# A change to a kernel

A Trainium2 kernel in raw Bass. Each change is traced through the code before it is run; then its result is given, and at the end why.

## The inputs

From the reference program:

~~~python
D_MODEL = 1024
BATCH = 1
SEQ = 256
DEPTH = 4
DEC_BATCH = 8
DEC_SEQ = 1
PAST_LEN = 1024
PAGE_SIZE = 128
N_MIXERS = 3
N_LAYERS_NSA = (DEPTH + 2) // 3
N_LAYERS_HGRN = (DEPTH + 1) // 3
N_LAYERS_SSD = DEPTH // 3
ADA_CHUNKS = 6
NORM_EPS = 1e-6
D_FF = 4 * D_MODEL
NSA_HEADS = 16
NSA_HEAD_DIM = D_MODEL // NSA_HEADS
NSA_KV_HEADS = 4
NSA_GROUP = NSA_HEADS // NSA_KV_HEADS
CMP_STRIDE = 16
CMP_LEN = 2 * CMP_STRIDE
CMP_HIDDEN = 2 * NSA_HEAD_DIM
SEL_BLOCK = 64
SEL_TOP_N = 16
WINDOW = 512
WIN_Q_BLOCK = 128
SEL_Q_BLOCK = 16
NSA_Q_W = NSA_HEADS * NSA_HEAD_DIM
NSA_KV_W = NSA_KV_HEADS * NSA_HEAD_DIM
NSA_IN_W = NSA_Q_W + 6 * NSA_KV_W + 3 * NSA_HEADS
REL_BUCKETS = 32
REL_MAX_DIST = 128
HG_EXPAND = 128
HG_HEADS = D_MODEL // HG_EXPAND
HG_DK = HG_EXPAND
HG_DV = D_MODEL // HG_HEADS
HG_CHUNK = 64
HG_IN_W = 2 * HG_HEADS * HG_DK + 2 * HG_HEADS * HG_DV
SSD_D_INNER = 2 * D_MODEL
SSD_HEAD_DIM = 64
SSD_HEADS = SSD_D_INNER // SSD_HEAD_DIM
SSD_GROUPS = 8
~~~

The reference program's inputs, by name, type and shape:

~~~text
x_prompt: float32 [1, 256, 1024]
x_sample: float32 [8, 1, 1024]
cache_nsa_kv: float32 [2, 80, 128, 4, 4, 64]
cache_nsa_win: float32 [2, 8, 512, 2, 4, 64]
state_hgrn: float32 [1, 8, 8, 128, 128]
state_ssd: float32 [1, 8, 32, 64, 128]
state_ssd_conv: float32 [1, 8, 3, 4096]
page_table: int32 [8, 8]
c_prompt: float32 [1, 1024]
c_sample: float32 [8, 1024]
rel_bias: float32 [32, 16]
hgrn_lower_bounds: float32 [4, 1024]
w_ada: float32 [4, 1024, 6144]
b_ada: float32 [4, 6144]
norm_gains: float32 [4, 4, 1024]
w_mlp_in: float32 [4, 1024, 4096]
w_mlp_out: float32 [4, 4096, 1024]
nsa_w_in: float32 [2, 1024, 2608]
nsa_cmp_pos: float32 [2, 2, 32, 64]
nsa_cmp_w1: float32 [2, 2, 2048, 128]
nsa_cmp_w2: float32 [2, 2, 128, 64]
nsa_w_out: float32 [2, 1024, 1024]
hg_w_in: float32 [1, 1024, 4096]
hg_norm: float32 [1, 128]
hg_w_out: float32 [1, 1024, 1024]
ssd_w_in: float32 [1, 1024, 6176]
ssd_conv_w: float32 [1, 4, 4096]
ssd_conv_b: float32 [1, 4096]
ssd_dt_bias: float32 [1, 32]
ssd_a_log: float32 [1, 32]
ssd_d: float32 [1, 32]
ssd_norm: float32 [1, 2048]
ssd_w_out: float32 [1, 2048, 1024]
~~~

## The kernel

This version passes the check below. Parts that the changes do not touch are left out, as marked.

~~~python
import math
from contextlib import ExitStack
import numpy as np
import concourse.bass as bass
from concourse import mybir
F32 = mybir.dt.float32
I32 = mybir.dt.int32
ALU = mybir.AluOpType
ACT = mybir.ActivationFunctionType
AX = mybir.AxisListType
D = 1024
DT = D // 128
# ... lines 13 to 57 left out
def _constants():
# ... lines 59 to 70 left out
    put("causal_mul", np.concatenate([t >= s, np.ones((128, 128)), t >= s], 1))
# ... lines 72 to 100 left out
    def on(self, instruction, by=1, times=1):
# ... lines 102 to 116 left out
def hybrid_trunk(nc, a, outs, consts, stop=None):
    (y_p, y_s, kv_p, kv_s, win_p, win_s, hg_p, hg_s, ssd_p, ssd_s, conv_p, conv_s) = outs
    ctx = ExitStack()
    with ctx:
# ... lines 121 to 138 left out
        ones = sb("ones", [128, 256])
# ... lines 140 to 144 left out
        PS = ctx.enter_context(nc.psum_tensor("PS", [128, 8, 512], F32))
# ... lines 146 to 186 left out
        dve_step = signal("dve_step")
# ... lines 188 to 206 left out
        class NormSignals:
            def __init__(self, n):
# ... lines 209 to 213 left out
                self.x_squared = signal(f"x_squared{n}")
                self.x_summed = signal(f"x_summed{n}")
# ... lines 216 to 221 left out
        def end_stage():
            for s in signals:
                s.close()
        def cols_of(w, k0=0):
            v = w[k0 * 128:(k0 + 8) * 128, :].rearrange("(k p) n -> p k n", p=128)
            return lambda k, i: v[:, :, bass.ds((k + 4 * i) * UC, UC)]
        def mlp_out_unit(w):
            v = w.rearrange("(g k p) n -> g p k n", g=4, p=128)
            return lambda k, i: v[k % 4, :, :, bass.ds((k // 4 + i) * UC, UC)]
        def ssd_out_unit(w):
            v = w.rearrange("(g k p) n -> g p k n", g=2, p=128)
            return lambda k, i: v[k % 2, :, :, (k // 2) * UC:(k // 2 + 1) * UC]
        units = []
        def group(n, source, loops=False):
            units.extend((source, k, loops) for k in range(n))
        FIRST = (("in", 0), ("in", 1), ("ada", 4), ("ada", 5), ("in", 2), ("ada", 6), ("ada", 7), ("in", 3), ("ada", 8),
                 ("ada", 9), ("in", 4), ("ada", 10), ("ada", 11))
        first_sources = {"in": cols_of(a["nsa_w_in"][0]), "ada": cols_of(a["w_ada"][0])}
        units.extend((first_sources["ada"], k, False) for k in range(4))
        for l in range(DEPTH):
            if l == 0:
                units.extend((first_sources[kind], k, False) for kind, k in FIRST)
                group(2, cols_of(a["nsa_w_out"][0]))
            elif l % 3 == 0:
                group(5, cols_of(a["nsa_w_in"][l // 3]))
                group(2, cols_of(a["nsa_w_out"][l // 3]))
            elif l % 3 == 1:
                group(8, cols_of(a["hg_w_in"][0]))
                group(2, cols_of(a["hg_w_out"][0]))
            else:
                units.extend((cols_of(a["ssd_w_in"][0]), k, False) for k in (*range(4, 12), *range(4)))
                group(4, ssd_out_unit(a["ssd_w_out"][0]))
            group(8, cols_of(a["w_mlp_in"][l]), True)
            group(8, mlp_out_unit(a["w_mlp_out"][l]), True)
        st = {"issued": 0, "used": 0}
        def issue(sp, upto):
            upto = min(upto, len(units))
            while st["issued"] < upto:
                u = st["issued"]
                source, k, loops = units[u]
                n = 0
                while loops and u + 4 * (n + 1) <= upto and units[u + 4 * n + 3][0] is source:
                    n += 1
                if n >= 2 and u >= SLOTS:
                    with sp.Fori(0, n) as i:
                        for j in range(4):
                            sp.wait_ge(w_used.sem, u + j - SLOTS + 1 + 4 * i)
                            w_loaded[(u + j) % SLOTS].on(
                                sp.dma_start(ring[:, (u + j) % SLOTS, :, :], source(k + j, i)), 16, n)
                    st["issued"] += 4 * n
                else:
                    if u >= SLOTS:
                        sp.wait_ge(w_used.sem, u - SLOTS + 1)
                    w_loaded[u % SLOTS].on(sp.dma_start(ring[:, u % SLOTS, :, :], source(k, 0)), 16)
                    st["issued"] += 1
        def stream(sp, end):
            issue(sp, end + SLOTS)
        def unit(pe, u, i=0):
            pe.wait_ge(w_loaded[u % SLOTS].sem, 16 * (u // SLOTS + 1) + 16 * i)
            return ring[:, u % SLOTS, :, :]
        bias_skew = arena[:, 20912:25008].rearrange("p (i h n) -> p i h n", i=2, h=HEADS)
        def ada_product(pe, w, bank):
            for k in range(8):
                for m in range(4):
                    ins = nc.tensor.matmul(PS[32 * m:32 * m + 32, bank, 0:128], cT[:, k, :],
                                           w[:, k, m * 128:(m + 1) * 128], start=k == 0, stop=k == 7)
            return ins
        def ada_bias(l, bank, i, first, turn):
            dst = mod[:, l % 2, bass.ds(i * turn + first, 4), :]
            bias = par[:, bass.ds(i * turn + (128 + l * 48 + first), 4)]
            src = PS[:, bank, 0:128].rearrange("p (m c) -> p m c", c=32)[:, :, 0:C]
            return nc.vector.tensor_tensor(dst, src, bc(bias, 2, C), ALU.add)
        mT_flat = mT[:, :, :].rearrange("p t n -> p (t n)")
        hT_flat = hT[:, :, :].rearrange("p t n -> p (t n)")
        sq = arena[:, AW - DT * T:AW].rearrange("p (t n) -> p t n", t=DT)
        def load_norm_table():
            nc.scalar.preload_act_table_set("natural_log_exp_and_others")
        def take_m(s, t, ps):
            s.m_squared.on(nc.scalar.activation(sq[:, t, :], ps, ACT.Square))
            s.m_moved.on(nc.scalar.activation(mT[:, t, :], ps, ACT.Copy))
# ... lines 302 to 308 stand in the diff
            summed.on(ins)
        def sum_m(pe, s, t, bank):
            pe.wait_ge(s.m_squared.sem, s.m_squared.at(t + 1))
            ins = nc.tensor.matmul(PS[:, bank, 0:T], ones[:, 0:128], sq[:, t, :], start=t == 0, stop=t == DT - 1)
            if t == DT - 1:
                s.m_summed.on(ins)
        def rms_act(act, summed, done, bank):
            step = stepper(act, act_step)
            act.wait_ge(summed.sem, summed.at(1))
            step(nc.scalar.activation(rstd[:, :], PS[:, bank, 0:T], ACT.Ln, bias=eps[:, :], scale=1.0 / D))
            done.on(nc.scalar.activation(rstd[:, :], rstd[:, :], ACT.Exp, scale=-0.5))
        def post_dve(v, s, l, which, moved=None):
            step = stepper(v, dve_step)
            md = mod[:, l % 2]
            part = 3 * (which // 2) + 2
            step(nc.vector.tensor_tensor(coef_post[:, :, :], md[:, part * DT:(part + 1) * DT, :],
                                         bc(gain(l, which), 2, C), ALU.mult))
            for t, ready, k in moved or [(t, s.m_moved, 5 + t) for t in range(DT)]:
                v.wait_ge(ready.sem, ready.at(k))
                nc.vector.tensor_scalar_mul(mT[:, t, 0:SEQ], mT[:, t, 0:SEQ], coef_post[:, t, 0:1])
            step(nc.vector.tensor_tensor(mT[:, :, SEQ:T], mT[:, :, SEQ:T], coef_post[:, :, 1:C], ALU.mult))
            v.wait_ge(s.m_rstd.sem, s.m_rstd.at(1))
            def scale(p):
                m = mT[:, 2 * p:2 * p + 2, :]
                dve_step.on(nc.vector.tensor_tensor(m, m, bc(rstd[:, :], 1, 2), ALU.mult))
            first = dve_step.given
            scale(0)
            for p in range(4):
                if p < 3:
                    scale(p + 1)
                v.wait_ge(dve_step.sem, dve_step.at(first + p + 1))
                x = xT[:, 2 * p:2 * p + 2, :]
                s.x_done.on(nc.vector.tensor_tensor(x, x, mT[:, 2 * p:2 * p + 2, :], ALU.add))
        def pre_dve(v, s, l, which, after_post, early=None):
            step = stepper(v, dve_step)
            md = mod[:, l % 2]
            part = 3 * (which // 2)
            shift = md[:, part * DT:(part + 1) * DT, :]
            step(nc.vector.tensor_scalar_add(coef_pre[:, :, :], md[:, (part + 1) * DT:(part + 2) * DT, :], 1.0))
            step(nc.vector.tensor_tensor(coef_pre[:, :, :], coef_pre[:, :, :], bc(gain(l, which), 2, C), ALU.mult))
            if after_post:
                v.wait_ge(s.x_done.sem, s.x_done.at(4))
            samples = hT[:, :, SEQ:T]
            step(nc.vector.tensor_tensor(samples, xT[:, :, SEQ:T], coef_pre[:, :, 1:C], ALU.mult))
            if early:
                early(v)
            v.wait_ge(s.x_rstd.sem, s.x_rstd.at(1))
            def scale(p):
                s.x_scaled.on(nc.vector.tensor_tensor(hT[:, 2 * p:2 * p + 2, 0:SEQ], xT[:, 2 * p:2 * p + 2, 0:SEQ],
                                                      bc(rstd[:, 0:SEQ], 1, 2), ALU.mult))
            scale(0)
            step(nc.vector.tensor_tensor(samples, samples, bc(rstd[:, SEQ:T], 1, DT), ALU.mult))
            scale(1)
            s.h_sample.on(nc.vector.tensor_tensor(samples, samples, shift[:, :, 1:C], ALU.add))
            scale(2)
            scale(3)
            v.wait_ge(s.x_scaled.sem, s.x_scaled.at(4))
            for t in (6, 7):
                s.h_dve.on(nc.vector.tensor_scalar(hT[:, t, 0:SEQ], hT[:, t, 0:SEQ], coef_pre[:, t, 0:1],
                                                   shift[:, t, 0:1], ALU.mult, ALU.add))
        def pre_act(act, s, l, which, bank, after_post):
            for p in range(4):
                if after_post:
                    act.wait_ge(s.x_done.sem, s.x_done.at(p + 1))
                s.x_squared.on(nc.scalar.activation(sq[:, 2 * p, :], xT[:, 2 * p, :], ACT.Square))
                s.x_squared.on(nc.scalar.activation(sq[:, 2 * p + 1, :], xT[:, 2 * p + 1, :], ACT.Square))
            rms_act(act, s.x_summed, s.x_rstd, bank)
            shift = mod[:, l % 2, 3 * (which // 2) * DT:(3 * (which // 2) + 1) * DT, :]
            for t in range(6):
                if t % 2 == 0:
                    act.wait_ge(s.x_scaled.sem, s.x_scaled.at(t // 2 + 1))
                s.h_act.on(nc.scalar.activation(hT[:, t, 0:SEQ], hT[:, t, 0:SEQ], ACT.Identity,
                                                bias=shift[:, t, 0:1], scale=coef_pre[:, t, 0:1]))
        def wait_h(pe, s, k):
            if k == 0:
                pe.wait_ge(s.h_sample.sem, s.h_sample.at(1))
            if k < 6:
                pe.wait_ge(s.h_act.sem, s.h_act.at(k + 1))
            else:
                pe.wait_ge(s.h_dve.sem, s.h_dve.at(k - 5))
        def mlp_parts(l, h, s):
# ... lines 390 to 434 left out
            def pe_part(pe):
                def first_region(i, p):
                    return {1: 0, 7: 1, 5: 3, 6: 5, 4: 2, 2: 6, 3: 7}[i], p * HALF, p == 0, p == 1
                def second_region(i, p):
                    bank, at = {(1, 0): (0, 0), (1, 1): (0, 1), (7, 0): (1, 0), (7, 1): (1, 1), (5, 0): (3, 0),
                                (5, 1): (3, 1), (6, 0): (5, 0), (6, 1): (5, 1), (4, 0): (6, 0), (4, 1): (6, 1),
                                (2, 0): (6, 2), (2, 1): (7, 0), (3, 0): (7, 1), (3, 1): (7, 2)}[i, p]
                    return bank, at * HALF, at == 0, (i, p) in ((1, 1), (7, 1), (5, 1), (6, 1), (2, 0), (3, 1))
                def multiply(n, i):
# ... lines 444 to 448 left out
                    for p in range(2):
                        if n < 8:
                            bank, at, opens, closes = first_region(i, p)
                        else:
                            bank, at, opens, closes = second_region(i, p)
                            opens, closes = opens and n % 4 == 0, closes and n % 4 == 3
                        for k in range(4):
                            if n == 0 and i == 1 and p == 0:
                                wait_h(pe, h, k)
                            ins = nc.tensor.matmul(PS[:, bank, at:at + HALF], lhs[:, k, p * 128:(p + 1) * 128], rhs[:, k, :],
# ... lines 459 to 471 left out
                def sum_half(i, tiles, last=False):
                    for t in tiles:
                        ins = nc.tensor.matmul(PS[:, 2, 0:T], ones[:, 0:128], sq[:, 4 * i + t, :], start=i == 0 and t == 2,
# ... lines 475 to 522 left out
            def both(bank, at=0):
                return PS[:, bank, at * HALF:(at + 2) * HALF].rearrange("p (a n) -> p a n", a=2)
# ... lines 525 to 711 left out
        def page_numbers(sp, at, engine=mybir.EngineType.SP):
# ... lines 713 to 719 left out
        def pages(sp, L, items, engine=mybir.EngineType.SP):
# ... lines 721 to 756 left out
        def sample_columns(bank, w, k):
            for x in range(4):
                ins = nc.tensor.matmul(PS[32 * x:32 * x + NB, bank, 0:128], hT[:, k, SEQ:T],
# ... lines 760 to 976 left out
        def stage_nsa_compress(l):
# ... lines 978 to 1034 left out
            with nc.Block() as block:
# ... lines 1036 to 1057 left out
                def _(pe):
                    def position(r):
                        pe.wait_ge(cmp_weighted.sem, cmp_weighted.at(16 * r))
                        aux_ready.on(nc.tensor.matmul(PS[:, 3, r:r + 1], pos_terms[r], ones[:, 0:1], start=True, stop=True))
# ... lines 1062 to 1229 left out
                            ins = nc.scalar.activation(hid[:, 0:m], PS[:, n % 2, 0:m], ACT.Gelu_apprx_tanh,
                                                       bias=p["pos"][:, r:r + 1])
                        given.on(ins)
                    compressed(act, len(order) - 1)
            end_stage()
        def sample_places(l):
            p = nsa_places()
            P = Place(p["sample_end"])
            d = {"V": P(PAGES, 4, 2, KV * HD), "KT": P(2, 4, 512)}
            P = Place(P.at - 2 * 4 * 512)
            d["S"] = P(1602)
            d["PT"] = P(13, 128)
            d["osb"] = P(512)
            m = mT[:, :, :].rearrange("p t n -> p (t n)")
            d["oh"] = m[0:32, 0:1090]
            d["relb16"] = m[0:32, 1090:1106]
            d["relb"] = m[0:32, 1106:1234]
            d["misc"] = m[:, 1234:1298]
            d["gr"] = m[:, 1298:1301]
            d["gtmp"] = m[:, 1302:1350].rearrange("p (a h) -> p a h", a=3)
            d["new"] = m[:, 1350:1606].rearrange("p (a n) -> p a n", a=2)
            d["pn"] = m[0:NB, 1606:1862]
            d["imp"] = m[:, 1862:1926]
            d["slots"] = [ring[:, (st["used"] + 2 + i) % SLOTS, :, :].rearrange("p k n -> p (k n)") for i in range(SLOTS)]
            d["K"] = [x.rearrange("p (c j n) -> p c j n", c=4, j=4) for x in d["slots"]]
            d["vw"] = [x.rearrange("p (j c b n) -> p j c b n", j=2, c=4, b=2) for x in d["slots"][0:2]]
            return d
        k_chunks = [(0, 2), (1, 2), (0, 0), (1, 0), (0, 1), (1, 1)]
        def key_pages(sp, l, x):
            s, bank = k_chunks[x]
            K = sample_places(l)["K"][x % 4]
            pages(sp, l // 3, [(2 * c + s, 4 * bank + j, 2, K[:, c, j, :], k_loaded[x % 4])
                               for c in range(4) for j in range(4)])
        def stage_nsa_prompt(l):
            L = l // 3
            d = sample_places(l)
            p = nsa_places()
            P = p["rest"]
            kv, gates = p["kv"], p["gates"]
            near, bcmp = prompt_bias(p)
            later = P(2, HEADS - GRP, 128)
            S = P(3, GRP, 2, 256)
            Sc = P(3, GRP, 16)
            small = P(3, 3, GRP * 3)
            PT = P(GRP, 4, 128)
            PTc = P(GRP, 128)
            groups = [(k, i) for k in range(KV) for i in range(2)]
            cmul = con("cmp_mul").rearrange("p (i n) -> p i n", i=2)
            view = lambda n, j: small[:, n % 3, j, :].rearrange("p (g r) -> p g r", g=GRP)
            with nc.Block() as block:
                @block.sync
                def _(sp):
                    bias_far.on(sp.dma_start(later, bias_mats[:, :, GRP:, :]), 16)
                    o0 = NARROW_AT["past"][0]
                    loaded2.on(sp.dma_start(d["oh"], consts[1][:, o0:o0 + 1090]), 16)
                    loaded2.on(sp.dma_start(d["relb16"], a["rel_bias"]), 16)
                    for x in range(2):
                        for c in range(4):
                            src = a["cache_nsa_win"][L, 2 * c + x, :, 0].rearrange("(i p) k d -> p i (k d)", p=128)
                            k_loaded[x].on(sp.dma_start(d["K"][x][:, c], src), 16)
                @block.tensor
                def _(pe):
                    def scores(n):
                        k, i = groups[n]
                        rows, nk, at = slice(64 * (k % 2), 64 * (k % 2) + 64), 128 * (i + 1), k // 2
                        if n:
                            pe.wait_ge(scores_taken.sem, scores_taken.at(n))
                        other = slice(64 - 64 * (k % 2), 128 - 64 * (k % 2))
                        for g in range(GRP):
                            o = slice(256 * (g % 2), 256 * (g % 2) + nk)
                            nc.tensor.matmul(PS[:, g // 2, o], p["qT"][rows, at, g, i * 128:(i + 1) * 128],
                                             p["kT_sel"][rows, at, 0:nk], start=True, stop=True)
                            nc.tensor.matmul(PS[:, 2 + g // 2, o], p["qS"][at][g][other, i * 128:(i + 1) * 128],
                                             p["kT_win"][other, at, 0:nk], start=True, stop=True)
                        for g in range(GRP):
                            ins = nc.tensor.matmul(PS[:, 4, g * 16:g * 16 + N_CMP_P],
                                                   p["qT"][rows, at, g, i * 128:(i + 1) * 128],
                                                   p["kc_p"][rows, at, :], start=True, stop=True)
                        scores_ready.on(ins)
                    def turn(n):
# ... lines 1310 to 1315 stand in the diff
                            if g == 0:
                                for h in range(GRP):
                                    ins = nc.tensor.transpose(PS[0:N_CMP_P, 5 + x % 2, h * 128:(h + 1) * 128],
                                                              Sc[:, n % 3, h, 0:N_CMP_P], ident)
                            else:
                                for r in range(2):
                                    for kt in range(i + 1):
                                        ins = nc.tensor.transpose(
                                            PS[:, 5 + x % 2, (2 * r + kt) * 128:(2 * r + kt + 1) * 128],
                                            S[:, n % 3, g - 1, r, kt * 128:(kt + 1) * 128], ident)
                            pt_ready.on(ins)
                    def output(n):
                        k, i = groups[n]
                        if n:
                            pe.wait_ge(out_taken.sem, out_taken.at(n))
                        for half in range(2):
                            pair = [(2 * half + x, PS[64 * x:64 * x + 64, 7, half * 128:128 + half * 128]) for x in range(2)]
                            if half == 0:
                                pe.wait_ge(pt_taken.sem, pt_taken.at(5 * n + 1))
                            for g, o in pair:
                                nc.tensor.matmul(o, p["vc_p"][0:N_CMP_P, k * HD:(k + 1) * HD], PTc[0:N_CMP_P, g, :],
                                                 start=True, stop=False)
                            pe.wait_ge(pt_taken.sem, pt_taken.at(5 * n + 2 * half + 3))
                            for r in range(2):
                                for kt in range(i + 1):
                                    c0 = (768, 1280)[r] + k * HD
                                    for g, o in pair:
                                        ins = nc.tensor.matmul(o, kv[:, kt, c0:c0 + HD], PT[:, g, 2 * r + kt, :],
                                                               start=False, stop=r == 1 and kt == i)
                        out_ready.on(ins)
                    scores(0)
                    scores(1)
                    for n in range(len(groups)):
                        if n + 2 < len(groups):
                            scores(n + 2)
                        turn(n)
                        output(n)
                @block.vector
                def _(v):
                    step = stepper(v, dve_step)
                    v.wait_ge(bias_near.sem, bias_near.at(0))
                    def logits(n):
                        k, i = groups[n]
                        if n == 2:
                            v.wait_ge(bias_far.sem, bias_far.at(16))
                        b = n % 3
                        v.wait_ge(scores_ready.sem, scores_ready.at(n + 1))
                        if n >= 3:
                            v.wait_ge(pt_ready.sem, pt_ready.at(5 * (n - 2)))
                        for kt in range(i + 1):
                            src = PS[:, 0:4, :].rearrange("p (r x) (e n) -> p r (x e) n", r=2, e=2)[:, :, :, kt * 128:(kt + 1) * 128]
                            m = later[:, i - kt, 4 * k - 4:4 * k, :] if k else near[:, i - kt]
                            nc.vector.tensor_tensor(S[:, b, :, :, kt * 128:(kt + 1) * 128].rearrange("p g r n -> p r g n"), src,
                                                    bc(m, 1, 2), ALU.add)
                        src = PS[:, 4, 0:64].rearrange("p (g n) -> p g n", g=GRP)[:, :, 0:N_CMP_P]
                        step(nc.vector.tensor_tensor(Sc[:, b, :, 0:N_CMP_P], src, bcmp[:, i, 4 * k:4 * k + 4, :], ALU.add))
                        v.sem_inc(scores_taken.sem, 1)
                        scores_taken.given += 1
                        nk = 128 * (i + 1)
                        mx = view(n, 0)
                        nc.vector.tensor_reduce(mx[:, :, 1:3], S[:, b, :, :, 0:nk], AX.X, ALU.max)
                        step(nc.vector.tensor_reduce(mx[:, :, 0:1], Sc[:, b, :, 0:N_CMP_P], AX.X, ALU.max))
                        max_ready.on(nc.vector.tensor_scalar_mul(small[:, b, 0, :], small[:, b, 0, :], -1.0))
                    logits(0)
                    logits(1)
                    for n, (k, i) in enumerate(groups):
                        b, nk = n % 3, 128 * (i + 1)
                        sums, fac = view(n, 1), view(n, 2)
                        v.wait_ge(exp_ready.sem, exp_ready.at(n + 1))
                        c = Sc[:, b, :, 0:N_CMP_P]
                        step(nc.vector.tensor_tensor(c, c, bc(cmul[:, i], 1, GRP), ALU.mult))
                        step(nc.vector.tensor_reduce(sums[:, :, 0:1], c, AX.X, ALU.add))
                        step(nc.vector.tensor_scalar_max(small[:, b, 1, :], small[:, b, 1, :], 1e-30))
                        step(nc.vector.reciprocal(small[:, b, 1, :], small[:, b, 1, :]))
                        gt = gates[:, i, :].rearrange("p (r k g) -> p k g r", r=3, k=KV)[:, k]
                        step(nc.vector.tensor_tensor(fac, sums, gt, ALU.mult))
                        probs_ready.on(nc.vector.tensor_tensor(c, c, fac[:, :, 0:1].broadcast_to([128, GRP, N_CMP_P]),
                                                               ALU.mult))
                        for g in range(GRP):
                            s = S[:, b, g, :, 0:nk]
                            probs_ready.on(nc.vector.tensor_tensor(s, s, bc(fac[:, g, 1:3], 2, nk), ALU.mult))
                        if n + 2 < len(groups):
# ... lines 1398 to 1443 left out
        def stage_nsa_sample(l):
# ... lines 1445 to 1460 left out
            with nc.Block() as block:
# ... lines 1462 to 1481 left out
                def _(pe):
# ... lines 1483 to 1486 left out
                    for bank, c0, n in ((3, 1024, 66), (2, 512, 512), (0, 0, 512), (1, 512, 512)):
                        nc.tensor.matmul(PS[:, bank, 0:n], d["relb"], d["oh"][:, c0:c0 + n], start=True, stop=False)
# ... lines 1489 to 1495 left out
                    def turn(i):
# ... lines 1497 to 1499 left out
                        if at == 0:
                            s, bank = chunks[x]
# ... lines 1502 to 1510 left out
                    def scores(i):
                        x, at = divmod(i, 2)
                        s, bank = chunks[x]
                        pe.wait_ge(pt_taken.sem, pt_taken.at(2 * i + 2))
                        pe.wait_ge(pt_taken2.sem, pt_taken2.at(2 * i + 2))
                        for c in range(4):
                            ins = nc.tensor.matmul(PS[32 * c:32 * c + 32, bank, :], p["qpad"][:, 2 * c + s, at, :],
# ... lines 1518 to 1828 left out
        def mixer_hgrn(l, h_signals):
# ... lines 1830 to 1856 left out
            ahead = 2
# ... lines 1858 to 1897 left out
            def dve_part(v):
# ... lines 1899 to 1910 left out
                for h in range(HG_H):
                    ins = nc.vector.tensor_tensor_scan(cum[:, h, :], ones[:, :], E[:, h, :], 0.0, ALU.mult, ALU.add)
                step(ins)
                exponents(0)
                for n in range(ahead):
# ... lines 1916 to 1919 left out
            def rest():
# ... lines 1921 to 1934 left out
                with nc.Block() as block:
# ... lines 1936 to 1941 left out
                    def _(v):
                        step = stepper(v, dve_step)
                        for n, (m, i) in enumerate(levels):
                            if n >= ahead:
                                v.wait_ge(exp_ready.sem, exp_ready.at(n - ahead + 1))
# ... lines 1947 to 1974 left out
                        v.wait_ge(exp_ready.sem, exp_ready.at(len(levels) + 1 - ahead))
# ... lines 1976 to 1978 left out
                    def _(act):
                        for n in range(ahead, len(levels) + 1):
# ... lines 1981 to 1985 left out
                            act.wait_ge(max_ready.sem, max_ready.at(n - ahead))
# ... lines 1987 to 1990 left out
                    def _(pe):
                        for n, (m, i) in enumerate(levels + [(0, 7)]):
                            if n < len(levels):
                                pe.wait_ge(probs_ready.sem, probs_ready.at(max(n + 1 - ahead, 0)))
# ... lines 1995 to 2021 left out
                with nc.Block() as block:
# ... lines 2023 to 2034 left out
                    bank = lambda i: (2, 3, 4, 5, 6, 0, 1)[i % 7]
# ... lines 2036 to 2051 left out
                    def _(pe):
# ... lines 2053 to 2080 left out
                        for i, (r, x, h) in enumerate(rounds):
# ... lines 2082 to 2086 left out
                            pt_ready.on(nc.tensor.matmul(PS[:, bank(i), :], kt[32 * c:32 * c + NB, r, :],
# ... lines 2088 to 2097 left out
                    def _(v):
# ... lines 2099 to 2107 left out
                        for i, (r, x, h) in enumerate(rounds):
                            v.wait_ge(pt_ready.sem, pt_ready.at(i + 1))
                            for y in range(4):
                                b = 4 * x + y
                                ins = nc.vector.scalar_tensor_tensor(
                                    S[h][:, b, :], S[h][:, b, :], f[:, h, SEQ + b:SEQ + b + 1],
                                    PS[:, bank(i), y * 128:(y + 1) * 128], ALU.mult, ALU.add)
# ... lines 2115 to 2122 left out
                with nc.Block() as block:
# ... lines 2124 to 2135 left out
                    def _(pe):
                        for h in range(HG_H):
                            pe.wait_ge(given.sem, given.at(h + 1))
                            mm_ready.on(nc.tensor.matmul(PS[:, h, 0:T], ones[:, 0:128], mT[:, h, :], start=True, stop=True))
# ... lines 2140 to 2169 left out
        def mixer_ssd(l, h_signals):
# ... lines 2171 to 2238 left out
            def act_part(act):
# ... lines 2240 to 2243 left out
                for n in range(48):
# ... lines 2245 to 2252 left out
                    if n == 3:
# ... lines 2254 to 2257 left out
                        dt_log.on(nc.scalar.activation(absx, absx, ACT.Ln, bias=ones[0:32, 0:1]))
# ... lines 2259 to 2270 left out
            def dve_part(v):
# ... lines 2272 to 2290 left out
                dt_cum.on(nc.vector.tensor_tensor_scan(cum[:, 0:SEQ], ones[0:32, :], absx[:, 0:SEQ], 0.0,
# ... lines 2292 to 2309 left out
            def rest():
# ... lines 2311 to 2579 left out
                with nc.Block() as block:
# ... lines 2581 to 2604 left out
                    def _(pe):
                        for g in range(SSD_G):
                            pe.wait_ge(taken.sem, taken.at(g + 1))
                            nc.tensor.matmul(PS[:, g, 0:T], ones[:, 0:128], sq[:, 2 * g, :], start=True, stop=False)
                            mm_ready.on(nc.tensor.matmul(PS[:, g, 0:T], ones[:, 0:128], sq[:, 2 * g + 1, :],
# ... lines 2610 to 2616 left out
        def stage_first():
            s1 = norm_signals[1]
# ... lines 2619 to 2642 left out
            (in_sp, in_pe, in_act, in_dve), rest = mixer_nsa(0, s1)
# ... lines 2644 to 2646 left out
            with nc.Block() as block:
# ... lines 2648 to 2659 left out
                def _(pe):
# ... lines 2661 to 2675 left out
                    rms_pe(pe, s1.x_squared, s1.x_summed, 3)
# ... lines 2677 to 2705 left out
                def _(act):
# ... lines 2707 to 2718 left out
                    for t in range(DT):
                        act.wait_ge(mm_taken.sem, mm_taken.at(t + 2))
                        s1.x_squared.on(nc.scalar.activation(sq[:, t, :], xT[:, t, :], ACT.Square))
                    rms_act(act, s1.x_summed, s1.x_rstd, 3)
# ... lines 2723 to 2729 left out
                    for t in range(6):
                        s1.h_act.on(nc.scalar.activation(hT[:, t, 0:SEQ], hT[:, t, 0:SEQ], ACT.Identity,
                                                         bias=shift[:, t, 0:1], scale=coef_pre[:, t, 0:1]))
                    act.wait_ge(taken.sem, taken.at(1))
                    nc.scalar.activation(lbe, lbe, ACT.Exp)
                    bounds_raised.on(nc.scalar.activation(col32[:, 1:2], col32[:, 1:2], ACT.Exp))
                    act.wait_ge(aux_taken.sem, aux_taken.at(1))
                    bias_kept.on(act.dma_start(bias_dram[:, nb:], bcmp.rearrange("p a b c -> p (a b c)")), 16)
                    in_act(act)
                @block.vector
                def _(v):
                    step = stepper(v, dve_step)
                    nc.vector.memset(eps[:, :], EPS)
                    nc.vector.memset(cT[:, :, :], 0.0)
                    step(nc.vector.memset(ones[:, :], 1.0))
                    v.wait_ge(mm_ready.sem, mm_ready.at(1))
                    mm_taken.on(nc.vector.tensor_copy(mT[:, :, 0:C],
                                                      PS[:, 4, 0:DT * C].rearrange("p (t c) -> p t c", c=C)))
                    for n in range(DT):
                        v.wait_ge(mm_ready.sem, mm_ready.at(2 + n))
                        mm_taken.on(nc.vector.tensor_copy(xT[:, n, :], PS[:, 5 + n % 3, 0:T]))
                    for n, (i, r, o) in enumerate(spans):
                        v.wait_ge(mm_ready.sem, mm_ready.at(n + 10))
                        mm_taken.on(nc.vector.tensor_copy(par[:, o:o + r], PS[:, 4 + n % 4, 0:r]))
                    v.wait_ge(aux_ready.sem, aux_ready.at(1))
                    given.on(nc.vector.tensor_copy(bd, PS[0:HEADS, 2, :]))
                    v.wait_ge(s1.x_rstd.sem, s1.x_rstd.at(1))
                    for t in range(4):
                        s1.x_scaled.on(nc.vector.tensor_tensor(hT[:, 2 * t:2 * t + 2, :], xT[:, 2 * t:2 * t + 2, :],
                                                               bc(rstd[:, :], 1, 2), ALU.mult))
                    for u in range(4):
                        v.wait_ge(w_used.sem, u + 1)
                        ada_moved.on(nc.vector.tensor_copy(ada_tmp[:, :], PS[:, 0, 0:128]))
                        v.wait_ge(ada_turned.sem, ada_turned.at(u + 1))
                        ada_added.on(ada_bias(0, 1, 0, 4 * u, 16))
                    v.wait_ge(ada_added.sem, ada_added.at(4))
                    v.wait_ge(s1.x_scaled.sem, s1.x_scaled.at(4))
                    step(nc.vector.tensor_scalar_add(coef_pre[:, :, :], md[:, DT:2 * DT, :], 1.0))
                    coef_ready.on(nc.vector.tensor_tensor(coef_pre[:, :, :], coef_pre[:, :, :], bc(gain(0, 0), 2, C), ALU.mult))
                    v.wait_ge(coef_ready.sem, coef_ready.at(1))
                    step(nc.vector.tensor_tensor(samples, samples, coef_pre[:, :, 1:C], ALU.mult))
                    s1.h_sample.on(nc.vector.tensor_tensor(samples, samples, shift[:, :, 1:C], ALU.add))
                    for t in (6, 7):
                        s1.h_dve.on(nc.vector.tensor_scalar(hT[:, t, 0:SEQ], hT[:, t, 0:SEQ], coef_pre[:, t, 0:1],
                                                            shift[:, t, 0:1], ALU.mult, ALU.add))
                    step(nc.vector.tensor_tensor(lbt[:, 0], lbs[:, 0], lbs[:, 1], ALU.max))
                    for l in range(2, DEPTH):
                        step(nc.vector.tensor_tensor(lbt[:, 0], lbt[:, 0], lbs[:, l], ALU.max))
                    taken.on(nc.vector.tensor_tensor(lbe, lbs, bc(lbt[:, 0], 1, DEPTH), ALU.subtract))
                    cadd = con("cmp_add").rearrange("p (i n) -> p i n", i=2)
                    v.wait_ge(wide_in.sem, wide_in.at(16))
                    v.wait_ge(aux_ready.sem, aux_ready.at(2))
                    for i in range(2):
                        src = PS[:, 2, i * 240:(i + 1) * 240].rearrange("p (n h) -> p h n", h=HEADS)
                        ins = nc.vector.tensor_tensor(bcmp[:, i], src, bc(cadd[:, i], 1, HEADS), ALU.add)
                    aux_taken.on(ins)
                    v.wait_ge(bounds_raised.sem, bounds_raised.at(1))
                    step(nc.vector.tensor_tensor(lbt[:, 0], lbe[:, 0], lbe[:, 1], ALU.add))
                    for l in range(2, DEPTH):
                        step(nc.vector.tensor_tensor(lbt[:, 0], lbt[:, 0], lbe[:, l], ALU.add))
                    step(nc.vector.reciprocal(lbt[:, 1], lbt[:, 0]))
                    step(nc.vector.tensor_tensor(lbe, lbe, bc(lbt[:, 1], 1, DEPTH), ALU.mult))
                    step(nc.vector.tensor_tensor(lower[:, :], lbe[:, 0], lbe[:, 1], ALU.add))
                    step(nc.vector.tensor_tensor(lower[:, :], lower[:, :], lbe[:, 0], ALU.subtract))
                    step(nc.vector.tensor_scalar_mul(col32[:, 1:2], col32[:, 1:2], -1.0))
                    in_dve(v)
            end_stage()
            return rest
        def stage_trunk(l, source, mixer):
            s0, s1 = norm_signals
            proj_sp, proj_pe, proj_act = project_parts(*source, s0)
            (mlp_sp, mlp_pe, mlp_act, mlp_dve), mlp_early, mlp_moved = mlp_parts(l, s0, s1)
            rest = None
            if mixer:
                (next_sp, next_pe, next_act, next_dve), rest = mixer(l + 1, s1)
            else:
                next_sp, next_pe, next_dve = output_parts(s1)
            with nc.Block() as block:
                @block.sync
                def _(sp):
                    proj_sp(sp)
                    mlp_sp(sp)
                    next_sp(sp)
# ... lines 2813 to 2822 stand in the diff
                    proj_act(act)
                    rms_act(act, s0.m_summed, s0.m_rstd, 0)
                    pre_act(act, s0, l, 2, 1, True)
                    mlp_act(act)
                    rms_act(act, s1.m_summed, s1.m_rstd, 2)
                    if mixer:
                        pre_act(act, s1, l + 1, 0, 3, True)
                        next_act(act)
                @block.vector
                def _(v):
                    post_dve(v, s0, l, 1)
                    pre_dve(v, s0, l, 2, True, mlp_early)
                    mlp_dve(v)
                    post_dve(v, s1, l, 3, mlp_moved)
                    if mixer:
                        pre_dve(v, s1, l + 1, 0, True)
                    next_dve(v)
            end_stage()
            return rest
        mixers = (mixer_nsa, mixer_hgrn, mixer_ssd)
        rest = stage_first()
        for l in range(DEPTH):
            source = rest()
            rest = stage_trunk(l, source, mixers[(l + 1) % 3] if l + 1 < DEPTH else None)
_OUTS = [(1, SEQ, D), (NB, 1, D), (2, 1, SEQ, 4, KV, HD), (2, NB, 1, 4, KV, HD), (2, 1, SEQ, 2, KV, HD),
         (2, NB, WIN, 2, KV, HD), (1, 1, HG_H, 128, 128), (1, NB, HG_H, 128, 128),
         (1, 1, SSD_H, SSD_P, SSD_N), (1, NB, SSD_H, SSD_P, SSD_N), (1, 1, 3, CONV), (1, NB, 3, CONV)]
_INS = ['x_prompt', 'x_sample', 'cache_nsa_kv', 'cache_nsa_win', 'state_hgrn', 'state_ssd', 'state_ssd_conv',
        'page_table', 'c_prompt', 'c_sample', 'rel_bias', 'hgrn_lower_bounds', 'w_ada', 'b_ada', 'norm_gains',
        'w_mlp_in', 'w_mlp_out', 'nsa_w_in', 'nsa_cmp_pos', 'nsa_cmp_w1', 'nsa_cmp_w2', 'nsa_w_out',
        'hg_w_in', 'hg_norm', 'hg_w_out', 'ssd_w_in', 'ssd_conv_w', 'ssd_conv_b', 'ssd_dt_bias', 'ssd_a_log',
        'ssd_d', 'ssd_norm', 'ssd_w_out']
def kernel(**inputs):
    import concourse.bacc as bacc
    from concourse.bass_utils import run_bass_kernel_spmd
    nc = bacc.Bacc("TRN2", target_bir_lowering=False, num_devices=1)
    arrays, args = {}, {}
    for name in _INS:
        arr = np.ascontiguousarray(inputs[name])
        arrays[f"in_{name}"] = arr
        args[name] = nc.dram_tensor(f"in_{name}", arr.shape, mybir.dt.from_np(arr.dtype),
                                    kind="ExternalInput").ap()
    consts = []
    for name, arr in (("wide", WIDE), ("narrow", NARROW)):
        arrays[f"const_{name}"] = np.ascontiguousarray(arr)
        consts.append(nc.dram_tensor(f"const_{name}", arr.shape, F32, kind="ExternalInput").ap())
    outs = [nc.dram_tensor(f"out_{i}", s, F32, kind="ExternalOutput").ap() for i, s in enumerate(_OUTS)]
    hybrid_trunk(nc, args, outs, consts)
    r = run_bass_kernel_spmd(nc, [arrays], core_ids=[0])
    return tuple(r.results[0][f"out_{i}"] for i in range(len(_OUTS)))
~~~

## The check

Each version is built for the chip and then run in the instruction-level simulator with its race detector on. The run must end, and the outputs must be finite and agree with the reference within bounds. A version can fail by a data race, a semaphore race, a deadlock, NaN or inf, wrong values, a read of memory that it has not written, or a refusal by the build. The simulator fills memory that was never written with NaN and refuses most reads of bytes that still belong to an earlier tile. The race detector takes semaphore waits and drains, with what follows from them, as order. Queue order serves between TensorE's matmuls and transposes, except in the row-tile case below; on another engine it does not order a compute instruction's write after an earlier compute instruction's read, whatever the distance. It also counts as data races, when nothing orders them, two engines on one PSUM bank and 32-partition quadrant, reads included; two matmuls from different row tiles of one tiling mode into one bank and quadrant; and two Pool instructions in which different Q7 cores both read or both write the same 16 partitions, the cores being counted from each operand's start partition. A wait on an engine's compute instruction covers its earlier compute instructions. Most reads of SBUF or PSUM bytes last written under another tensor's name are refused, padding included.

## Change 1, to the kernel above

~~~diff
--- before.py
+++ after.py
@@ -302,7 +302,11 @@
         def banks_free(act, s):
             act.sem_inc(s.m_moved.sem, 4)
             s.m_moved.given += 4
-        def rms_pe(pe, squared, summed, bank):
+        def keep_clock(pe, out, n):
+            for _ in range(n):
+                nc.tensor.matmul(out, ones[:, 0:128], ones[:, :], start=True, stop=True)
+        def rms_pe(pe, squared, summed, bank, ahead=0):
+            keep_clock(pe, PS[:, bank, 0:256], ahead)
             for t in range(DT):
                 pe.wait_ge(squared.sem, squared.at(t + 1))
                 ins = nc.tensor.matmul(PS[:, bank, 0:T], ones[:, 0:128], sq[:, t, :], start=t == 0, stop=t == DT - 1)
@@ -1310,6 +1314,8 @@
                         k, i = groups[n]
                         for g in range(GRP + 1):
                             x = 5 * n + g
+                            if i == 0 and g == 2:
+                                keep_clock(pe, PS[:, 4, 256:512], 4)
                             if x >= 2:
                                 pe.wait_ge(pt_taken.sem, pt_taken.at(x - 1))
                             pe.wait_ge(probs_ready.sem, probs_ready.at(x + 1))
@@ -2813,10 +2819,12 @@
                 @block.tensor
                 def _(pe):
                     proj_pe(pe)
-                    rms_pe(pe, s0.x_squared, s0.x_summed, 1)
+                    rms_pe(pe, s0.x_squared, s0.x_summed, 1, 7)
+                    keep_clock(pe, PS[:, 2, 0:256], 6)
                     mlp_pe(pe)
                     if mixer:
-                        rms_pe(pe, s1.x_squared, s1.x_summed, 3)
+                        rms_pe(pe, s1.x_squared, s1.x_summed, 3, 7)
+                    keep_clock(pe, PS[:, 2, 0:256] if mixer else PS[:, 3, 0:256], 6)
                     next_pe(pe)
                 @block.scalar
                 def _(act):
~~~

### Trace

**Step 1. The diff, hunk by hunk.**
- Hunk 1 adds `keep_clock(pe, out, n)`: n matmuls of `ones[:, 0:128]` by `ones[:, :]` into `out`, each with `start=True, stop=True`, with no wait and no increment. `rms_pe` gains `ahead=0` and runs `keep_clock` on `PS[:, bank, 0:256]` before its first wait.
- Hunk 2, in `turn(n)` of `stage_nsa_prompt`, adds four matmuls into `PS[:, 4, 256:512]` when `i == 0 and g == 2`, ahead of that trip's waits.
- Hunk 3, in `stage_trunk`, adds seven matmuls into bank 1 before the s0 sum, six into bank 2 before `mlp_pe`, seven into bank 3 before the s1 sum, and six into bank 2 (bank 3 without a mixer) before `next_pe`.

**Step 2. Are the operands legal and written?** `ones = sb("ones", [128, 256])` gives a 128x128 stationary operand and a 128x256 moving one, both F32 in SBUF. The output is 128 partitions by 256 fp32, or 1 KiB, inside one 2 KiB bank. `PS[:, 4, 256:512]` ends exactly at the bank's end. The bytes of `ones` are filled by `step(nc.vector.memset(ones[:, :], 1.0))` in `stage_first`, and the existing sums already read columns 0:128. Columns 128:256 come from the same memset. Neither the build rules nor unwritten memory is in question.

**Step 3. `rms_pe` in `stage_first`.** The call `rms_pe(pe, s1.x_squared, s1.x_summed, 3)` leaves `ahead` at 0, so `range(0)` issues nothing. This stage's instructions are unchanged.

**Step 4. Hunk 2: data and has_written bits in bank 4.** `scores(n)` writes columns `g * 16 : g * 16 + N_CMP_P` of bank 4, g 0 to 3, all below column 64. Each uses `start=True, stop=True`, so no accumulation is open there when `keep_clock` clears the bits. The Trainium skill's PSUM page says `first_mm` clears bits, not data. The scores in columns 0:64 survive, and values are not harmed by this.

**Step 5. Hunk 2: who else uses bank 4, and when?** The Vector engine reads it in `logits`: `src = PS[:, 4, 0:64]...`, all 128 partitions. Columns 256:512 are disjoint from these, but the same PSUM page counts a collision by bank and 32-partition quadrant, whatever the address. The question is whether each `keep_clock` is ordered against each `logits` read.

**Step 6. First trip, n=0.** TensorE issues `scores(0)` and `scores(1)`, the latter after `scores_taken.at(1)`. In the loop `scores(2)` waits `scores_taken.at(2)`, so the bank 4 reads of `logits(0)` and `logits(1)` are finished. It then raises `scores_ready` to 3.

Next is `turn(0)`, with k=0 and i=0:
- g=0, x=0: waits `probs_ready.at(1)`.
- g=1, x=1: waits `probs_ready.at(2)`.
- g=2, x=2: `keep_clock` comes first and writes bank 4. Only after it come the waits `pt_taken.at(1)` and `probs_ready.at(3)`.

At the moment of the writes, TensorE knows `scores_taken` at 2 and `probs_ready` at 2 from the Vector engine.

**Step 7. The Vector side for n=0.** After `exp_ready.at(1)` it issues the compressed multiply, giving `probs_ready` 1, and then the four g multiplies, giving 2 to 5. None of these five waits for TensorE's turn. Then comes `if n + 2 < len(groups):`, whose body is left out; its evident pair is `logits(2)`, since only `logits(0)` and `logits(1)` are called before the loop and `scores(3)` needs `scores_taken.at(3)`.

Within `logits(2)` the waits are `bias_far.at(16)` and `scores_ready.at(3)`. The condition `n >= 3` is false, so no `pt_ready` wait exists. `scores_ready` 3 was given before `turn(0)`. Its read of bank 4 is therefore free to happen before, during or after the four added matmuls.

**Step 8. Could another wait supply the order?** For the read to precede the write, TensorE would need `scores_taken.at(3)` or a wait on a later Vector increment. The wait on `scores_taken.at(3)` is in `scores(3)`, issued in iteration 1, after `turn(0)`, and of `probs_ready` TensorE has waited only for 2. The wait on `pt_taken.at(x - 1)` at x=2 comes after `keep_clock`, and x=0 and x=1 have none.

For the write to precede the read, the Vector engine would need `pt_ready.at(3)` or more, or another wait that covers the added matmuls. The printed `logits` has no such wait for n=2. Lines 1398 on are unseen, so an extra wait there cannot be excluded on paper, though the printed `pt_ready` wait inside `logits` would then be superfluous.

**Step 9. A middle trip and the last.** At n=2 (k=1, i=0), `scores(4)` waits `scores_taken.at(4)`. `keep_clock` comes at x=12, after `pt_taken.at(10)` and `probs_ready.at(12)`. `logits(4)` waits `scores_ready.at(5)` and `pt_ready.at(10)`. The latter is the end of `turn(1)`, so it says nothing about x=12. The same gap stands.

At n=4 it is `logits(6)`, with `pt_ready.at(20)`, against x=22. At n=6, `n + 2 < 8` is false and `scores(7)` waited only `scores_taken.at(7)`. The read of `logits(7)` came at Vector trip n=5, before the `probs_ready` values of group 6, and the wait on `probs_ready.at(32)` covers it. So n=6 is ordered, while n=0, 2 and 4 are not.

**Step 10. Hunk 3, bank 2 before `mlp_pe`.** `rms_pe` has just waited for `x_squared.at(8)`, a ScalarE instruction after all of `proj_act` and the bank 0 read. ScalarE's earlier PSUM reads are covered, and `post_dve` reads no PSUM. This one is ordered.

**Step 11. Hunk 3, bank 2 after the s1 sum.** `rms_act(act, s1.m_summed, s1.m_rstd, 2)` reads bank 2 before `pre_act` issues the squares. TensorE waits `s1.x_squared.at(8)` first, so that read is covered when a mixer exists. Without a mixer bank 3 is chosen, avoiding the unfinished bank 2 read.

**Step 12. Hunk 3, `ahead=7` in banks 1 and 3.** These matmuls now stand before `squared.at(1)`, which formerly ordered the bank's previous readers. Whether the projection's or the MLP's last reads of banks 1 and 3 are covered depends on `project_parts` and `mlp_parts`, whose deciding lines are left out. The point stays open and is not needed.

**Step 13. Weighing.** Operands, values and bits hold, and no semaphore count changes, so a deadlock or a semaphore race has no source. The earliest fault is in `stage_nsa_prompt(0)`, which precedes every trunk stage. There, TensorE's writes to `PS[:, 4, 256:512]` and the Vector read of `PS[:, 4, 0:64]` share bank 4 in all four quadrants with no wait between them. A detector working from waits should report it on any schedule. The forecast is a data race by PSUM bank conflict.

Verdict before the run: it fails with a data race (chance of passing: 5 in 100).

### Result

The version failed with a data race.

~~~text
PsumBankConflict: PSUM bank conflict (core 0): PE WRITE(PS) and the earlier DVE READ(PS) both use PSUM bank 4, partitions 0-31, and nothing orders them: the earlier instruction is DVE instruction #341 and engine PE is only synchronized with DVE instructions through #336.
Prior Instruction I-3907 : DVE TensorTensor out=[dt.float32@arena_set+21680:[[25192, 128], [16, 4], [1, 15]]] in=[dt.float32@PS_set+2048:[[4096, 128], [16, 4], [1, 15]], dt.float32@arena_set+10860:[[25192, 128], [1, 60]]] op=AluOpType.add  update:S[dve_step]++1
Current Instruction I-3428 :  PE Matmult out=[dt.float32@PS_set+2304:[[4096, 128], [1, 256]]] in=[dt.float32@ones_set:[[256, 128], [1, 256]], dt.float32@ones_set:[[256, 128], [1, 128]]] start_tensor_calc=True stop_tensor_calc=True tile_size=(128, 128) tile_position=(0, 0) 
~~~

## Trying a fix

Steps 5 to 8 found it: DVE #341 is the `Sc` addition of `logits(2)`, five instructions past #336, `probs_ready` 2. The fillers need a bank whose reader TensorE has awaited; `pt_taken.at(x - 1)` frees bank `5 + x % 2`. Step 12's early fillers likewise need move waits.

~~~diff
--- before.py
+++ after.py
@@ -1315,8 +1315,8 @@
                         for g in range(GRP + 1):
                             x = 5 * n + g
-                            if i == 0 and g == 2:
-                                keep_clock(pe, PS[:, 4, 256:512], 4)
                             if x >= 2:
                                 pe.wait_ge(pt_taken.sem, pt_taken.at(x - 1))
+                            if i == 0 and g == 2:
+                                keep_clock(pe, PS[:, 5 + x % 2, 0:256], 4)
                             pe.wait_ge(probs_ready.sem, probs_ready.at(x + 1))
                             if g == 0:
@@ -2820,7 +2820,10 @@
                 def _(pe):
                     proj_pe(pe)
+                    pe.wait_ge(s0.m_moved.sem, s0.m_moved.at(DT + 4))
                     rms_pe(pe, s0.x_squared, s0.x_summed, 1, 7)
                     keep_clock(pe, PS[:, 2, 0:256], 6)
                     mlp_pe(pe)
+                    for t, ready, k in mlp_moved:
+                        pe.wait_ge(ready.sem, ready.at(k))
                     if mixer:
                         rms_pe(pe, s1.x_squared, s1.x_summed, 3, 7)
~~~

After `pt_taken.at(x - 1)` the transposes may write that bank anyway, and they overwrite the filler's columns they use. In the trunk TensorE waits for the moves that `post_dve` already awaits, so no cycle arises. The waits likely cover the last readers of banks 1 and 3. A left-out reader outside `mlp_moved`, or a reader of bank 2 in `mlp_early`, could still show a second conflict. Chance of passing: 80 in 100.

The patched version passed the check.

The run confirms the cure of the bank 4 conflict, not on a chip. The fillers no longer cover the `pt_taken` wait. The try's "likewise need move waits" guesses at left-out lines: step 12 left that open. They may order more than needed and hold the trunk fillers until the last moves. "DVE #341 is the `Sc` addition of `logits(2)`" also rests on a left-out loop body.

## Why change 1 failed

The rule comes from the message and the Trainium skill's PSUM page: two engines must not be on one bank and 32-partition quadrant unordered, even at disjoint columns. Before the change, only `scores(n)` wrote bank 4 in this stage's printed TensorE code, behind `scores_taken.at(n)` for every n above 0.

A chip would be harmed if the accesses overlapped: the PSUM page gives `PSUM_COLLISION` and wrong read data for TensorE writes against VectorE reads.

The trace in hindsight. Steps 6 to 8 decided it. The counts for n=2, 4 and 6 in step 9 recompute correctly, though no run shows those trips alone.

Step 7 inferred the `logits(2)` call from the left-out body after `if n + 2 < len(groups):`; the message's DVE instruction fits it. Steps 10 and 11 lean on left-out parts for their banks, and step 12 left banks 1 and 3 open. Step 10's "This one is ordered" goes further than its argument: `pre_dve` also runs `mlp_early`, which step 10 does not weigh and whose body is left out. The patched version keeps all those trunk matmuls but adds waits before the ones of step 12, so its pass does not settle whether they were ordered without them. The six into bank 2 before `mlp_pe` gained no wait directly in front, and nothing was raised there.

To carry over. When filler matmuls are added to a PSUM bank, check every other engine's access to that bank in the 32-partition quadrants that the fillers write, whatever the columns. Unless a draining barrier of all engines stands between the two, each must either be covered by a wait already passed at the point of insertion, not by one issued later in the loop, or itself wait for the filler matmuls.
